# A change to a kernel

A Trainium2 kernel in Tile. Each change is traced through the code before it is run; then its result is given, and at the end why.

## The inputs

From the reference program:

~~~python
D_MODEL = 1024
BATCH = 1
SEQ = 512
DEPTH = 2
N_META = 16
HEAD_DIM = 64
D_MIX = D_MODEL
GROUP_W = D_MIX // 4
N_HEADS = GROUP_W // HEAD_DIM
D_FF = 4 * D_MODEL
RET_CHUNK = 64
GLA_CHUNK = 16
ROPE_BASE = 10000.0
RWKV_DECAY_RANK = 64
RWKV_A_RANK = 64
RWKV_V_RANK = 32
RWKV_G_RANK = 160
S5_CH = 16
S5_GROUPS = GROUP_W // S5_CH
S5_STATE = 64
NORM_EPS = 1e-6
RWKV_LN_EPS = 64e-5
RET_COLS = 4 * GROUP_W
HGRN_COLS = 4 * GROUP_W
RWKV_SPLITS = (GROUP_W, GROUP_W, GROUP_W, RWKV_DECAY_RANK, RWKV_A_RANK, RWKV_G_RANK)
RWKV_COLS = sum(RWKV_SPLITS)
S5_COLS = GROUP_W
N_IN = RET_COLS + HGRN_COLS + RWKV_COLS + S5_COLS
kernel_name = 'hybrid_parallel_heads_ret_hgrn2_rwkv7_s5'
_first_inputs = setup_inputs
_narrow_inputs = setup_inputs
~~~

The reference program's inputs, by name, type and shape:

~~~text
x: float32 [1, 512, 1024]
meta_tokens: float32 [16, 1024]
norm_mix_g: float32 [2, 1024]
w_in: float32 [2, 1024, 3360]
hgrn_lb_logits: float32 [2, 256]
hgrn_norm_g: float32 [2, 64]
rwkv_mu: float32 [2, 1056]
rwkv_w0: float32 [2, 256]
rwkv_w_up: float32 [2, 64, 256]
rwkv_a0: float32 [2, 256]
rwkv_a_up: float32 [2, 64, 256]
rwkv_g_up: float32 [2, 160, 256]
rwkv_k_k: float32 [2, 256]
rwkv_k_a: float32 [2, 256]
rwkv_r_k: float32 [2, 4, 64]
rwkv_ln_w: float32 [2, 256]
rwkv_ln_b: float32 [2, 256]
rwkv_v0: float32 [1, 256]
rwkv_v_down: float32 [1, 256, 32]
rwkv_v_up: float32 [1, 32, 256]
s5_a_re: float32 [2, 16, 64]
s5_a_im: float32 [2, 16, 64]
s5_log_dt: float32 [2, 16]
s5_b_re: float32 [2, 16, 64, 16]
s5_b_im: float32 [2, 16, 64, 16]
s5_c_re: float32 [2, 16, 16, 64]
s5_c_im: float32 [2, 16, 16, 64]
s5_d: float32 [2, 256]
s5_glu_w: float32 [2, 256, 256]
s5_glu_b: float32 [2, 256]
w_out: float32 [2, 1024, 1024]
norm_ffn_g: float32 [2, 1024]
w_ffn_up: float32 [2, 1024, 4096]
w_ffn_down: float32 [2, 4096, 1024]
norm_f_g: float32 [1024]
~~~

## The kernel

This version passes the check below. Parts that the changes do not touch are left out, as marked.

~~~python
import math, contextlib, numpy as np
import concourse.bass as bass
import concourse.tile as tile
from concourse import mybir
F32=mybir.dt.float32; F32R=mybir.dt.float32r; U8=mybir.dt.uint8; I32=mybir.dt.int32
AF=mybir.ActivationFunctionType; ALU=mybir.AluOpType
T=528; NM=16; PADT=48; TP=576
def consts():
    c={}
    c['ident']=np.eye(128,dtype=np.float32)
    c['onesb']=np.kron(np.eye(2),np.ones((64,64))).astype(np.float32)
    s=np.arange(64)
    rho=(s[:,None]<=s[None,:]); al=(s[:,None]<s[None,:])
    c['gmask']=np.tile(np.concatenate([rho,al],1),(2,1)).astype(np.float32)
    m1=(s[:,None]//32==s[None,:]//32)&(s[:,None]%32<16)&(s[None,:]%32>=16)
    c['m1']=np.tile(m1,(2,1)).astype(np.float32)
    rows=np.arange(12)
    c['dmask']=np.repeat((rows[:,None]//4==np.arange(3)[None,:]),64,1).astype(np.float32)
    f=np.arange(128); w=np.arange(64)
    c['hmask']=np.stack([(f[:,None]//(2*m)==w[None,:]//m)&((f[:,None]//m)%2==0) for m in (1,2,4,8,16,32)],1).astype(np.float32)
    c['causal']=(f[:,None]<=f[None,:]).astype(np.float32)
    half=32
# ... lines 23 to 29 left out
    c['cs']=np.stack([cs,sn],1).astype(f32)
    g=np.ones((128,3,8)); e=np.ones((128,3,8))
    for si,(t0,C,L) in enumerate(LSEGS):
        for u in range(2*C):
            for h in range(2):
                p=-(t0+L*(u%C)+np.arange(L)+1.0)*lg[2*(u//C)+h]
                g[:L,si,2*u+h]=np.exp(p); e[:L,si,2*u+h]=64e-6*np.exp(2*p)
    c['gtab']=g.astype(f32); c['etab']=e.astype(f32)
    c['ind']=np.stack([((rows[:,None]%4)//2==a)&(rows[:,None]%2==f[None,:]//64) for a in range(2)],1).astype(np.float32)
    return c
SEGS=((0,3),(3,6),(6,9))
C05=float(np.float32(math.exp(-0.5)))
class Env:
    pass
import heapq, collections
STEP=1; WARM=6500.0; LEAST=3200.0; SWITCH=.092; KEEP=1.5; WCOLS=256; WCOST=.112; WSAFE=.4; FLB=2; NPRE=3; TURNS=10; NPS=[3,3,1,1]
class _Engine:
    def __init__(s,eng,name,sched): s.eng=eng; s.name=name; s.sched=sched
    def __getattr__(s,op):
        f=getattr(s.eng,op)
        def g(*a,**k): s.sched.record(s.name,op,f,a,k)
        return g
class _Op:
    __slots__=("e","op","f","a","k","deps","pre","cost","succ","ready","cols","nbytes","chain","label","pri","order","mode","at")
TICK=10.24/3
def _box(x):
    sh=x.tensor.shape; st=[1]*len(sh)
    for i in range(len(sh)-2,-1,-1): st[i]=st[i+1]*sh[i+1]
    o=x.offset; dims=[(s,n) for s,n in x.ap if n>1 and s]
    hi=o+sum(s*(n-1) for s,n in dims)
    lo=[]; r=o
    for s in st: lo.append(r//s); r%=s
    up=list(lo)
    for s,n in dims:
        d=next((i for i in range(len(st)) if s%st[i]==0 and sh[i]>1),None)
        if d is None or up[d]+s//st[d]*(n-1)>=sh[d]: return (o,hi,None)
        up[d]+=s//st[d]*(n-1)
    return (o,hi,tuple(zip(lo,up)))
def _meet(a,b):
    if a[0]>b[1] or b[0]>a[1]: return False
    if a[2] is None or b[2] is None: return True
    return all(p<=w and v<=q for (p,q),(v,w) in zip(a[2],b[2]))
def _within(a,b):
    if a==b: return True
    if a[2] is None or b[2] is None: return False
    return all(v<=p and q<=w for (p,q),(v,w) in zip(a[2],b[2]))
class Sched:
    def __init__(s,tc):
        s.tc=tc; nc=s.nc=tc.nc
        s.clk={n:.57 for n in ("tensor","vector","scalar","gpsimd","sync")}; s.queue=(.57,0.0); s.recent=[]; s.tiling=(None,None); s.bank={}; s.tag={}; s.idle=None
        s.prev={}; s.tags={}; s.psum=set(); s.done={}; s.label=''; s.pri=None; s.after=set()
        s.start()
        for n in s.clk: setattr(s,n,_Engine(getattr(nc,n),n,s))
    def __getattr__(s,n): return getattr(s.nc,n)
    def start(s): s.ops=[]; s.wr={}; s.rd={}; s.users={}; s.first={}
    def tile(s,pool,pn,shape,dt,name,tag,bufs,psum=False):
        x=pool.tile(shape,dt,name=name,tag=tag,bufs=bufs)
        n=x.tensor.name
        if psum: s.psum.add(n); s.bank[n]=x; s.tag[n]=tag
        s.tags.setdefault((pn,tag),(bufs,[]))[1].append(n)
        return x
    def record(s,e,op,f,a,k):
        o=_Op(); o.e=e; o.op=op; o.mode=o.at=None; o.f=f; o.a=a; o.k=k; o.succ=[]; o.cols=o.nbytes=0; o.ready=0.0; o.chain=None; o.label=s.label; o.pri=s.pri
        if s.pri is not None: s.pri+=1
        out=k["out"] if "out" in k else a[0]
        ins=[x for x in list(a)+list(k.values()) if hasattr(x,"tensor") and x is not out]
        n=1
        for d in out.shape[1:]: n*=d
        price(o,out,ins,n)
        i=len(s.ops); deps=set()
        if op=="matmul":
            t=(out.tensor.name,out.offset)
            if k.get("start"): s.first[t]=i
            else: o.chain=s.first.get(t)
        if op=="matmul" and not k.get("start") or op=="copy_predicated": ins.append(out)
        for x,w in [(y,0) for y in ins]+[(out,1)]:
            t=x.tensor.name
            b=(0,1<<40,((0,1<<40),)) if t in s.psum else _box(x)
            W=s.wr.setdefault(t,[]); R=s.rd.setdefault(t,[])
            for c,j in W:
                if j!=i and _meet(b,c): deps.add(j)
            if w:
                for c,j in R:
                    if j!=i and _meet(b,c): deps.add(j)
                s.wr[t]=[(c,j) for c,j in W if not _within(c,b)]+[(b,i)]
                s.rd[t]=[(c,j) for c,j in R if j==i or not _within(c,b)]
            else: R.append((b,i))
            u=s.users.setdefault(t,[])
            if not u or u[-1]!=i: u.append(i)
            o.ready=max(o.ready,s.done.get(t,0.0))
        o.deps=deps; o.order=s.after-deps; s.ops.append(o)
    def run(s,key,back=False):
        ops=s.ops; N=len(ops)
        clk={e:0.0 for e in s.clk} if back else dict(s.clk); hw,dma=(0.0,0.0) if back else s.queue; mode,place=s.tiling; recent=collections.deque(s.recent); act=sum(x for _,x in recent); idle=[0]*N
        ready={e:[] for e in clk}; late={e:[] for e in clk}
        left=[len(o.succ if back else o.pre) for o in ops]; at=[0.0 if back else o.ready for o in ops]; T=[0.0]*N; Z=[0.0]*N
        push=heapq.heappush; pop=heapq.heappop
        for i,o in enumerate(ops):
            if not left[i]: push(late[o.e],(at[i],i))
        for _ in ops:
            t=1e18
            for x in clk:
                p=late[x]; r=ready[x]
                while p and p[0][0]<=clk[x]:
                    i=pop(p)[1]; push(r,(key[i],i))
                u=clk[x] if r else p[0][0] if p else 1e18
                if u<t: t=u; e=x
            p=late[e]; r=ready[e]
            while p and p[0][0]<=t:
                i=pop(p)[1]; push(r,(key[i],i))
            if e!="tensor" or back: i=pop(r)[1]; o=ops[i]; c=o.cost
            else:
                x=r[0]
                if ops[x[1]].mode!=mode:
                    y=min((y for y in r if y[0]<x[0]+KEEP and ops[y[1]].mode==mode),default=None)
                    if y is not None: x=y
                if x is r[0]: pop(r)
                else: r.remove(x); heapq.heapify(r)
                i=x[1]; o=ops[i]; c=o.cost
                if s.idle is not None:
                    p=clk[e]; n=0
                    while n<32:
                        while recent and recent[0][0]<p-TICK: act-=recent.popleft()[1]
                        if p+WCOST<=t:
                            if act<WARM: recent.append((p,WCOLS)); act+=WCOLS; n+=1
                            p+=WCOST
                            continue
                        while recent and recent[0][0]<t-TICK: act-=recent.popleft()[1]
                        if act>=LEAST: break
                        recent.append((t,WCOLS)); act+=WCOLS; n+=1; t+=WCOST; p=t
                    idle[i]=n
                    if n: mode=(128,128)
                if o.mode!=mode: c+=SWITCH
                elif o.at is not None and o.at!=place: c=c/2+.006
                mode=o.mode; place=o.at
                recent.append((t,o.cols)); act+=o.cols
            T[i]=t
            if o.nbytes:
                clk[e]=t+.06
                if back: hw=max(hw,t)+max(o.cost,o.nbytes/360e3); z=hw+.65
                else: hw=max(hw,t)+o.cost; z=dma=max(dma,hw+(.784 if e=="scalar" else .65))+o.nbytes/360e3
            else:
                z=clk[e]=t+c
            Z[i]=z
            for j,l in (o.pre if back else o.succ):
                if z+l>at[j]: at[j]=z+l
                left[j]-=1
                if not left[j]: push(late[ops[j].e],(at[j],j))
        return T,Z,(clk,(hw,dma),(mode,place),list(recent),idle)
    def flush(s,turns=0):
        ops=s.ops
        last={}
        for (pn,tag),(bufs,names) in s.tags.items(): last.setdefault(pn,[]).extend(names[-bufs:])
        for (pn,tag),(bufs,names) in s.tags.items():
            for q,t in enumerate(names):
                if t not in s.users: continue
                if q>=bufs: before=[names[q-bufs]]
                else: before=last.get(pn-1,[]) if isinstance(pn,int) else []
                mine=set(s.users[t]); old=set(i for x in before for i in s.users.get(x,[])); at=max([s.done.get(x,0.0) for x in before],default=0.0)
                for i in s.users[t]:
                    if not ops[i].deps&mine: ops[i].deps|=old; ops[i].ready=max(ops[i].ready,at)
        for o in ops: o.pre=[(j,lat(ops[j],o)) for j in o.deps]+[(j,-1e9) for j in o.order]
        for i,o in enumerate(ops):
            for j,l in o.pre: ops[j].succ.append((i,l))
        chain=lambda x: [o.pri-1e9 if o.pri is not None else x[i if o.chain is None else o.chain] for i,o in enumerate(ops)]
        best=None; key=list(range(len(ops)))
        def attempt(key,n):
            nonlocal best
            for it in range(n):
                if it: key=chain([-z for z in s.run([-z for z in Z],True)[1]])
                T,Z,state=s.run(key); m=max(Z)
                if best is None or m<max(best[1]): best=T,Z,state
        attempt(key,1)
        if turns:
            best=None; attempt(chain([-z for z in s.run([-z for z in s.run(key)[1]],True)[1]]),turns)
        T,Z,(s.clk,s.queue,s.tiling,s.recent,idle)=best
        for t in s.users: s.done[t]=max(Z[i] for i in s.users[t])
        for k,i in s.keep_warm(T,idle):
            if k is None: o=ops[i]; e=o.e; x=o.f(*o.a,**o.k)
            else: e="tensor"; x=s.nc.tensor.matmul(s.bank[k][:,:WCOLS],s.idle[:,:128],s.idle[:,:WCOLS],start=True,stop=True)
            if e in s.prev: s.tc.add_manual_dep(x.ins,s.prev[e].ins.name,mybir.DependencyInfo(mybir.DependencyClass.NoSync,mybir.DependencyReason.DATA),reason="order")
            s.prev[e]=x
        s.start()
    def keep_warm(s,T,idle):
        ops=s.ops; order=sorted((t,i) for i,t in enumerate(T))
        first={}
        for t,i in order:
            o=ops[i]
            if o.e=="tensor":
                n=(o.k["out"] if "out" in o.k else o.a[0]).tensor.name
                if n not in first: first[n]=t
        free={}
        for (pn,tag),(bufs,names) in s.tags.items():
            if names[0] not in s.psum: continue
            for q,n in enumerate(names):
                if n in first:
                    old=names[q-bufs] if q>=bufs else None
                    free[n]=0.0 if old is None else s.done.get(old,0.0)
        by={}
        for n in free: by.setdefault(s.tag[n],[]).append((first[n],n))
        for x in by.values(): x.sort()
        out=[]; at=dict.fromkeys(by,0)
        for t,i in order:
            if idle[i]:
                for g,x in by.items():
                    while at[g]<len(x) and x[at[g]][0]<t: at[g]+=1
                f,n=min(((free[x[at[g]][1]],x[at[g]][1]) for g,x in by.items() if at[g]<len(x)),default=(1e9,None))
                p=t-WCOST*idle[i]
                for _ in range(idle[i]):
                    if f+WSAFE<=p: out.append((n,i))
                    p+=WCOST
            out.append((None,i))
        return out
AFTER={"vector":.07,"scalar":.05,"tensor":.165,"gpsimd":.0}
WAIT={"vector":.034,"scalar":.035,"tensor":.054,"gpsimd":.079,"sync":.02}
def lat(p,c):
    if p.nbytes: return .92
    if p.e=="tensor" and c.e=="tensor": return 0.0
    return AFTER[p.e]+(.104 if p.e==c.e=="vector" else .092 if p.e==c.e=="scalar" else WAIT[c.e])
def price(o,out,ins,n):
    e=o.e; op=o.op; d=lambda x: math.prod(x.shape[1:])
    if op=="dma_start":
        flat=all(all(p[0]==q[0]*q[1] for p,q in zip(x.ap[1:],x.ap[2:])) for x in (out,ins[0]))
        o.nbytes=4*n*out.shape[0]; o.cost=.457 if flat or out.shape[0]<64 and out.space!=ins[0].space else .63; return
    if e=="tensor":
        up=lambda x: 32 if x<=32 else 64 if x<=64 else 128
        start=lambda x: x.offset//math.prod(x.tensor.shape[1:])
        K=ins[0].shape[0]; M=out.shape[0]; o.mode=(up(K),up(M)); o.at=(start(ins[0]),start(out)) if min(o.mode)<128 else None
        w=.0045+M/1200.0
        if op=="transpose": o.cols=n*K/128.0; o.cost=w
        elif ins[0].dtype==F32R: o.cols=n*K/128.0; o.cost=max(w,n/2250.0+.004)
        else: o.cols=2*n*K/128.0; o.cost=max(2*w,n/600.0+.003)
        return
    ps=any(str(x.space).endswith(bass.MemoryType.PSUM) for x in ins)
    n=max([n]+[d(x) for x in ins])
    if e=="vector":
        if op=="tensor_tensor_scan": o.cost=.06+n*.00213
        elif op=="copy_predicated": o.cost=.06+n*.00143
        elif op=="reciprocal": o.cost=.11+n*.0063
        elif op in ("tensor_scalar","tensor_copy"): o.cost=.115+n*(.00104 if ps else .0006)
        else: o.cost=.135+n*.00103 if ps else .1+n*.00112
    elif e=="scalar": o.cost=.14+n*.00084+.06*(len(ins)>1)
    elif op=="memset": o.cost=.06+n*.00083
    elif o.k.get("op")==ALU.pow: o.cost=.19+.2035*n
    elif op=="tensor_copy": o.cost=.4+n*.00065
    else: o.cost=.37+n*(.00157 if o.k.get("op")==ALU.subtract else .00205)
def c4(x):
    return x.rearrange("p a (c t) -> p a c t",t=64)
def fl2(x):
    return x.rearrange("p u t -> p (u t)")
def fl(x):
    return x.rearrange("p a c t -> p a (c t)")
def head_rsqrt(E,tag,sq,k,nm,mx,t,u):
# ... lines 283 to 285 left out
    for c in range(k):
        for a in range(2):
            nc.tensor.matmul(p[:,c,a],sq[:,a,64*c:64*c+64],E.onesb[:,0::64],start=True,stop=True)
    nc.vector.tensor_scalar(out=t,in0=p.rearrange("p c a h -> p (c a h)"),scalar1=mx,scalar2=None,op0=ALU.max)
    nc.gpsimd.tensor_tensor(out=t,in0=t,in1=E.mhalf[0:64,0:4*k],op=ALU.pow)
    yield
# ... lines 292 to 296 left out
    for a in range(2):
        q=E.ps([128,64*k],f"hq{a}"+nm,tag)
        nc.tensor.matmul(q,E.ind[:4*k,a],u.rearrange("p c t -> p (c t)"),start=True,stop=True)
        r.append(q)
    return r
def tm_norm(E,po,P,eps,nm,center,tg,scale=1.0/64):
# ... lines 303 to 319 left out
def back(E,tag,xs,pt,n,nm):
    t=E.ps([128,n],f"bk{pt}{tag}{nm}",tag)
    for e,P,x in xs:
        E.nc.tensor.transpose(t[:,e:e+P],x[:P,128*pt:128*pt+128],E.ident[:P,:P])
    return t
LSEGS=((0,1,16),(16,2,128),(272,2,128))
def units(x,L):
    return x.rearrange("p a (c t) -> p (a c) t",t=L)
def tmajor(E,tag,src,L,nm):
    U=src.shape[1]
    p=E.ps([L,U,128],"tm"+nm,tag)
    for u in range(U): E.nc.tensor.transpose(p[:,u],src[:,u],E.ident)
    return p
def lin_attn(E,tag,sg,si,AT,Q,K,v,ds,tot,S,scale,eps,tk,tx,ty):
# ... lines 334 to 338 left out
    xf=x.rearrange("p u h d -> p (u h) d")
    if ds is not None:
        nc.gpsimd.tensor_tensor(out=xf,in0=v.rearrange("p u (h d) -> p (u h) d",h=2),in1=ds.unsqueeze(2).to_broadcast([L,2*U,64]),op=ALU.mult)
    yield
    p=E.ps([128,U,64],"kv"+sg,tag)
    for u in range(U):
        if si==2 and u%2: continue
        for hp in range(2):
            q=slice(64*hp,64*hp+64)
            mm(p[q,u],kt[:,u,q],v[:,u,q],start=True,stop=True)
    pv=p.rearrange("p (a c) d -> p a c d",a=2)
    for hp in range(2):
        q=slice(64*hp,64*hp+64)
        if si==0: nc.scalar.copy(S[q,0,:,hp],pv[q,:,0])
        else:
            for c in range(2 if si==1 else 1):
                if tot is None: TT(out=S[q,i0+c+1,:,hp],in0=S[q,i0+c,:,hp],in1=pv[q,:,c],op=ALU.add)
                else:
                    for a in range(2):
# ... lines 358 to 363 left out
    pf=po.rearrange("p u h d -> p (u h) d")
    if ds is None: nc.scalar.copy(xf,pf)
    else: TT(out=xf,in0=pf,in1=xf,op=ALU.add)
    vv=E.sb([128,2*U],"nv"+sg,"nv"+sg[0],1)[:L]
# ... lines 368 to 376 left out
def gated(E,tag,sg,si,x,g,out):
    nc=E.nc
    t0,C,L=LSEGS[si]; U=2*C
    g_,gz=g
    nc.scalar.activation(g_,gz,AF.Tanh,scale=0.5)
    nc.vector.scalar_tensor_tensor(out=g_,in0=g_,scalar=1.0,in1=gz,op0=ALU.add,op1=ALU.mult)
    p=E.ps([128,2,C*L],"bk"+sg,tag)
    for u in range(U): nc.tensor.transpose(p[:,u//C,L*(u%C):L*(u%C)+L],x[:,u].rearrange("p h d -> p (h d)"),E.ident[:L,:L])
    for a in range(2): out(a,t0,C*L,p[:,a],g_[:,a])
    yield
def states(E,tag,sg,S,k):
    if S is None:
        S=E.sb([128,k+1,2,64],f"S{sg}",tag)
        E.nc.gpsimd.memset(S[:,0],0.0)
    else: E.nc.scalar.copy(S[:,0],S[:,k])
    return S
def hgrn(E,load,par,out,layer,tag="hg"):
    nc=E.nc
    TT=nc.vector.tensor_tensor; STT=nc.vector.scalar_tensor_tensor; TS=nc.vector.tensor_scalar; ACT=nc.scalar.activation
    mm=nc.tensor.matmul
    S=E.sb([128,4,2,2,64],f"Sh{layer}","Sh"); nc.gpsimd.memset(S,0.0)
    A={}; Bd={}
# ... lines 399 to 401 left out
    for si,(t0,C,L) in enumerate(LSEGS):
# ... lines 403 to 406 left out
        Q=load("q",si,"h0"); f_=load("f",si,"h1"); v=load("i",si,"h2")
# ... lines 408 to 414 left out
        F=f_
# ... lines 416 to 418 left out
        QK=st("QK","h4")
        nc.gpsimd.tensor_tensor(out=QK,in0=Q,in1=K,op=ALU.mult)
        TT(out=Q,in0=Q,in1=F,op=ALU.mult)
        AT=A[L]; B=Bd[L]
# ... lines 423 to 425 left out
        def bd(m):
            for hp in range(2):
                q=slice(64*hp,64*hp+64)
                nc.scalar.copy(B[q,:,hp].rearrange("p u (b t) -> p u b t",t=m),Qu.rearrange("p u (b z t) -> p u b z t",z=2,t=m)[q,:,:,1])
# ... lines 430 to 432 left out
        while m<L:
            half=m==64; R=64 if half else L; nb=L//(2*m)
            if li: bd(m); yield
            P=E.ps([R,2*U,L//2],f"lv{m}{sg}",tag)
# ... lines 437 to 442 left out
            N=2*n//(2*m)
# ... lines 444 to 457 left out
        def fin(si=si,sg=sg,x=x,n=n):
            yield
            g=(E.sb([128,2,n],"g"+sg,"h1"),load("g",si,"h3"))
            yield from gated(E,tag,sg,si,x,g,lambda a,t0,w,o,g: out(a,t0,w,o,par['ng'],g))
        if si==0: first=fin()
        else:
            if si==1: yield from first
            yield from fin()
def ret(E,load,cs,out,layer,tag="mx"):
    nc=E.nc
    TT=nc.vector.tensor_tensor; STT=nc.vector.scalar_tensor_tensor; ACT=nc.scalar.activation
    mm=nc.tensor.matmul
    S=E.sb([128,4,2,2,64],f"Sr{layer}","s6"); nc.gpsimd.memset(S,0.0)
    for si,(t0,C,L) in enumerate(LSEGS):
# ... lines 472 to 478 left out
        for nm,ta,tb_ in (("q","s1","s2"),("k","s3","s10")):
            qk.append((load(nm,si,ta),load(nm+"s",si,tb_)))
        yield
        vt=E.sb([128,U,128],"tv"+sg,"s8")[:L]
# ... lines 483 to 487 left out
        Q,K=units(qk[0][0],L),units(qk[1][0],L)
        AT=E.sb([L,U,2,L],"AT"+sg,"s5")
        yield
        for u in range(U):
            P=[E.ps([L,L],f"rs{hp}{u}{sg}",tag) for hp in range(2)]
# ... lines 493 to 500 left out
def rwkv(E,load,par,wts,out,layer,vfirst,tag="rw"):
    nc=E.nc
    TT=nc.vector.tensor_tensor; STT=nc.vector.scalar_tensor_tensor; TS=nc.vector.tensor_scalar; ACT=nc.scalar.activation
    mm=nc.tensor.matmul; V=nc.vector
    c3=lambda x:x.rearrange("p a (c t) -> p (a c) t",t=64)
    def dims(i):
        c0,c1=SEGS[i]
        k=c1-c0; sg=f"L{layer}c{c0}"
        def st(shape,nm,tg=None,bufs=1): return E.sb(shape,f"{nm}_{sg}",tg or "R"+nm,bufs)
        return c0,k,64*k,64*c0,sg,4*k,2*k,st
    at=dict(early=0,rest=0,main=0,fin=0); X_={}; Y_={}
    def early():
        for sn in range(len(SEGS)):
# ... lines 514 to 537 left out
            W=st([128,2*k,65],"W")
# ... lines 539 to 549 left out
    def main():
        Zs=None
        for sn in range(len(SEGS)):
# ... lines 553 to 559 left out
            wl=st([128,2*k,1],"wl"); nc.gpsimd.tensor_copy(wl,W[:,:,64:65])
            for hp,q in enumerate(ha):
                STT(out=rv[q,:,1+hp,:],in0=c3(kk)[q],scalar=-1.0,in1=W[q,:,0:64],op0=ALU.mult,op1=ALU.mult)
                TT(out=bv[q,:,hp,:],in0=c3(aa)[q],in1=Wi[q],op=ALU.mult)
            TT(out=rav[:,:,:,0,:],in0=c4(r),in1=W[:,:,1:65].rearrange("p (a c) t -> p a c t",a=2),op=ALU.mult)
            TT(out=kx,in0=kx,in1=g_,op=ALU.mult)
            for hp,q in enumerate(ha): TT(out=bv[q,:,1-hp,:],in0=c3(kx)[q],in1=Wi[q],op=ALU.mult)
            yield
            Gm=st([128,k,4,128],"Gm")
            Gh=Gm.rearrange("p c (a h) t -> p c a h t",h=2)
            Gf=Gm.rearrange("p c h t -> p (c h) t")
            for pt in range(2):
                G=[E.ps([128,k,128],f"G{hp}{pt}{sg}",tag) for hp in range(2)]
# ... lines 573 to 578 left out
            sa=E.scr[layer][c0//3]; sd=E.sd
            for hp,q in enumerate(ha): nc.sync.dma_start(sa[:,hp::2],Gf[q,hp::2,64:128])
            X=st([4*nb,16,16],"X")
            for b in range(4):
# ... lines 583 to 588 left out
            if layer>0:
# ... lines 590 to 604 left out
                TT(out=zv,in0=vf,in1=zv,op=ALU.add)
            for hp,q in enumerate(ha): nc.scalar.copy(rv[q,:,2-hp,:],c3(zv)[q])
            bo=st([128,2,n],"bo")
            for p in range(2):
# ... lines 609 to 657 left out
            A1=st([128,H,64],"A1"); X1=st([128,H,64],"X1"); E2=st([128,H,64],"E2")
            for hp,q in enumerate(ha):
                TT(out=A1[q],in0=Gf[q,hp::2,64:128],in1=E.m1[q].unsqueeze(1).to_broadcast([64,H,64]),op=ALU.mult)
            yield
            Uu=st([128,H,64],"Uu","Rbkp"); Tat=st([128,H,64],"Tat")
            def each(nm,w,x,y):
                px=E.ps([128,H,w],nm+sg,tag)
                for j in range(nb): mm(px[ha[j%2],j//2],x(ha[j%2],j),y(ha[j%2],j//2),start=True,stop=True)
                return px
            nc.scalar.copy(X1,each("px",64,lambda q,j: A1[q,j//2],lambda q,j: Dm[q,j]))
            yield
            DX=st([128,H,32],"DX","Ru"); lo=[slice(64*hp,64*hp+32) for hp in range(2)]; hi=[slice(64*hp+32,64*hp+64) for hp in range(2)]
# ... lines 670 to 687 left out
            for c in range(k):
                S=E.ps([128,2,64],f"S{c}{sg}",tag)
                for pt in range(2):
                    for q in ha: mm(S[q,pt],Tat[q,2*c+pt],Zs[q,c,pt],start=True,stop=True)
                for hp,q in enumerate(ha): TT(out=tav[q,c,:,64*hp:64*hp+64],in0=S[q],in1=Uu[q,2*c:2*c+2],op=ALU.add)
                yield
                zp=E.ps([128,2,64],f"zp{c}{sg}",tag)
# ... lines 695 to 708 left out
                if r0 or c==k-1:
                    P=r0+64
                    xs.append((64*(c+1)-P,P,tm_norm(E,[x[:P] for x in po],P,64e-5,f"rw{c}{sg}",True,tag)))
                yield
            Y_[sn]=(xs,bo); at["main"]=sn+1
    def fin():
        for sn in range(len(SEGS)):
            nc.label=f'rf{sn}'
            c0,k,n,o0,sg,nb,H,st=dims(sn)
# ... lines 718 to 736 left out
def dve_exp(nc,out,x,w):
    V=nc.vector
    k,r,ki=w
    V.tensor_scalar(out=r,in0=x,scalar1=-87.0,scalar2=88.0,op0=ALU.max,op1=ALU.min)
    V.tensor_scalar(out=k,in0=r,scalar1=LOG2E,scalar2=12582912.0,op0=ALU.mult,op1=ALU.add)
    V.tensor_scalar(out=k,in0=k,scalar1=12582912.0,scalar2=None,op0=ALU.subtract)
# ... lines 743 to 751 left out
def dve_sincos(nc,s,c,x,w):
    V=nc.vector
# ... lines 754 to 756 left out
    P=2*math.pi
# ... lines 758 to 775 left out
def cmul(V,or_,oi,ar,ai,br,bi,t):
    V[0].tensor_tensor(out=or_,in0=ar,in1=br,op=ALU.mult)
    V[0].tensor_tensor(out=t[0],in0=ai,in1=bi,op=ALU.mult)
    V[1].tensor_tensor(out=oi,in0=ar,in1=bi,op=ALU.mult)
    V[1].tensor_tensor(out=t[1],in0=ai,in1=br,op=ALU.mult)
    V[0].tensor_tensor(out=or_,in0=or_,in1=t[0],op=ALU.subtract)
    V[1].tensor_tensor(out=oi,in0=oi,in1=t[1],op=ALU.add)
NCH=132
def s5_small(E,sb,lre,lim,ldt):
    nc=E.nc; V=nc.vector
    def st(nm,dt=F32): return sb([128,16],"s5"+nm,"s5"+nm,1,dt)
    TT=lambda o,a,b,op: V.tensor_tensor(out=o,in0=a,in1=b,op=op)
# ... lines 788 to 803 left out
    for j in range(9):
        c2,s2=(ph,mag) if j==0 else (st(f"c2{j}"),st(f"s2{j}"))
        V.scalar_tensor_tensor(out=s2,in0=s,scalar=2.0,in1=c,op0=ALU.mult,op1=ALU.mult)
        TT(c2,c,c,ALU.mult); TT(t0,s,s,ALU.mult); TT(c2,c2,t0,ALU.subtract)
        us.append((c2,s2)); c,s=c2,s2
    return dict(a=(ar,ai),z=(zr,zi),m4=m4,u4=us[2:])
HG=4
MATS=(("CT",[128,2,4,2,64],"s5"),("WN",[128,2,4,2,64],"s6"),("M1",[128,4,2,64],"s7"),("P",[128,2,4,132],"s8"))
def s5_mats(E,sb,sm,bc,l,hf,tag="mx"):
# ... lines 813 to 815 left out
    def st(nm,sh,tg): return sb(sh,nm+sg,tg)
    sh=[128,HG,16]
    tm_=st("tm",[128,2,HG,16],"s0"); t=(tm_[:,0],tm_[:,1])
    W=[st("Wr",[128,HG,7,16],"s1"),st("Wi",[128,HG,7,16],"s2")]
    for x in W: G.memset(x[:,:,4:],0.0)
    br,bi,cr,ci=[bc[:,i,bs] for i in range(4)]
    B=lambda x: x[:,sl].unsqueeze(2).to_broadcast(sh)
# ... lines 823 to 832 left out
    C=[st("Cr",[128,HG,4,16],"s3"),st("Ci",[128,HG,4,16],"s10")]
# ... lines 834 to 838 left out
    CT=st("CT",[128,2,HG,2,64],"s5"); WN=st("WN",[128,2,HG,2,64],"s6"); M1=st("M1",[128,HG,2,64],"s7")
# ... lines 840 to 858 left out
    H=st("H",[64,HG,2,16],"s11"); nc.scalar.copy(H.rearrange("p g a c -> p g (a c)"),p)
# ... lines 860 to 864 left out
    P=st("P",[128,2,HG,NCH],"s8")
    G.memset(P[:,0,:,0:1],1.0); G.memset(P[:,1,:,0:1],0.0)
    tb=st("tb",[128,2,HG,64],"s11")
    b=1; j=0
    while b<NCH:
        w=min(b,NCH-b)
        u=[x[:,sl].unsqueeze(2).to_broadcast([128,HG,w]) for x in sm['u4'][j]]
        cmul(M_,P[:,0,:,b:b+w],P[:,1,:,b:b+w],P[:,0,:,:w],P[:,1,:,:w],u[0],u[1],[tb[:,0,:,:w],tb[:,1,:,:w]])
# ... lines 873 to 875 left out
def s5(E,sm,bc,par,wts,out,l,mats=None,tag="mx"):
    nc=E.nc; V=nc.vector; mm=nc.tensor.matmul; ACT=nc.scalar.activation; G=nc.gpsimd
    TT=V.tensor_tensor; STT=V.scalar_tensor_tensor
    du=E.s5d[l]
    for hf in range(2):
        sg=f"s{l}{hf}"; nc.label=f"s5{hf}"
        sl=slice(8*l+HG*hf,8*l+HG*hf+HG); bs=slice(HG*hf,HG*hf+HG)
        def st(nm,sh,tg): return E.sb(sh,nm+sg,tg)
        if mats is None: CT,WN,M1,P=yield from s5_mats(E,E.sb,sm,bc,l,hf)
        else:
            CT,WN,M1,P=[st(nm,sh,tg) for nm,sh,tg in MATS]
            for x,y in zip((CT,WN,M1,P),mats[hf]): nc.sync.dma_start(x,y)
        yield
        U=st("U",[128,HG,NCH],"s10")
# ... lines 890 to 893 left out
        M=lambda x,gt: x[:,gt].rearrange("p a c -> p (a c)")
        I=[st("Ir",[128,HG,NCH],"s11"),st("Ii",[128,HG,NCH],"s12")]
# ... lines 896 to 902 left out
        J=[st("Jr",[128,HG,NCH],"s1"),st("Ji",[128,HG,NCH],"s2")]; t=st("tt",[128,HG,NCH],"s3")
# ... lines 904 to 910 left out
        Y=I
# ... lines 912 to 914 left out
        X=[st("Xr",[128,HG,NCH+1],"s1"),st("Xi",[128,HG,NCH+1],"s2")]
# ... lines 916 to 958 left out
D=1024; KT=8; FF=4096
_PCOLS={}
def _layout():
    off=0
    for l in range(2):
        for nm,w in (("nmg",8),("nfg",8),("mu",9),("w0",2),("a0",2),("k_k",2),("k_a",2),("r_k",2),("ln_w",2),("ln_b",2),("v0",2),("lbl",2),("ng",1),("d",2),("glub",2)):
            _PCOLS[nm,l]=(off,w); off+=w
    _PCOLS["fg",0]=(off,8); off+=8
    return off
NPAR=_layout()
def _pack_params(I,np):
    P=np.zeros((128,NPAR),np.float32)
    cols=lambda v:v.reshape(-1,128).T
    def put(nm,l,a):
        o,w=_PCOLS[nm,l]; P[:a.shape[0],o:o+a.shape[1]]=a
    for l in range(2):
# ... lines 975 to 981 left out
        put("ng",l,np.tile(I['hgrn_norm_g'][l],2).reshape(128,1))
    put("fg",0,cols(I['norm_f_g']))
    return P
_CC={}
def _pack_consts(np):
    c=consts(); off=0; parts=[]
    for nm in c:
        if nm=="cs": continue
        a=c[nm]; w=int(np.prod(a.shape[1:]))
        _CC[nm]=(off,a.shape); off+=w
        b=np.zeros((128,w),np.float32); b[:a.shape[0]]=a.reshape(a.shape[0],w)
        parts.append(b)
    return np.ascontiguousarray(np.concatenate(parts,1))
def _inputs(I,np):
    I={k:np.asarray(v) for k,v in I.items()}
    A={}
# ... lines 998 to 1022 left out
    A['s5b']=bc.reshape(128,4,2,128).transpose(2,0,1,3).reshape(2,128,512)
    return {k:np.ascontiguousarray(v) for k,v in A.items()}
PROJ="wa k r v s hq hf hi g0 g1 rq rk rv hg rg".split()
WORD=[[[int(z) for z in x] for x in y.split()] for y in "6 02 4,6 02 4".split(",")]
FIRST=3
def _tiles():
    at=dict(wa=2816,k=2304,v=2560,r=2048,g0=2944,s=3104,hq=1024,hf=1280,hi=1536,hg=1792,rq=0,rk=256,rv=512,rg=768)
    return [at[n]+128*i for n in PROJ if n!="g1" for i in range(1 if n in ("wa","g0") else 2)]
HALF=((0,272),(272,528))
RWP=dict(wa=(6,1,128),k=(2,2,128),v=(4,2,128),r=(0,2,128),g0=(7,1,128),g1=(8,1,32))
def build(tc,A,o_ap):
    nc=Sched(tc)
    V=nc.vector; ACT=nc.scalar.activation; mm=nc.tensor.matmul
    TT=V.tensor_tensor; STT=V.scalar_tensor_tensor; TS=V.tensor_scalar
    E=Env(); E.nc=nc
    with tc.tile_pool(name="kp",bufs=1) as kp, tc.tile_pool(name="ps",bufs=1,space=bass.MemoryType.PSUM) as pp:
        np_=[0]; nps=dict(zip(("hv","rw","hg","mx"),NPS))
        def ps(shape,nm,tag):
            t=nc.tile(pp,'ps',[128,512],F32,nm,tag,nps[tag],True)
            n=1
            for s in shape[1:]: n*=s
            v=t[:shape[0],:n]
            if len(shape)==3: v=v.rearrange("p (a b) -> p a b",a=shape[1])
            if len(shape)==4: v=v.rearrange("p (a b c) -> p a b c",a=shape[1],b=shape[2])
            return v
        E.ps=ps
        def keep(shape,nm,tag=None,bufs=1,dt=F32): return nc.tile(kp,'kp',shape,dt,nm,tag or nm,bufs)
        def pooled(pool):
            np_[0]+=1; q=np_[0]; return lambda shape,nm,tag,bufs=1,dt=F32: nc.tile(pool,q,shape,dt,nm,tag,bufs)
        class Weights:
            def __init__(s,jobs,n):
                s.p=[(src[:,4*i:4*i+4],m) for src,m in jobs for i in range(src.shape[1]//4)]
                s.at_={}; s.raw={}; s.hl={}; s.at=0; s.n=0
                for j in range(n): s.load(j)
            def load(s,j):
                if j<len(s.p):
                    src,m=s.p[j]
                    s.at_[j]=len(nc.ops); s.raw[j]=keep([128,4,m],f"wr{j}","wraw",3)
                    nc.sync.dma_start(s.raw[j],src)
            def ahead(s):
                j=s.n; s.n+=1
                if j<len(s.p):
                    m=s.p[j][1]; raw=s.raw.pop(j)
                    if j<len(s.p)-8: hi=keep([128,4,m],f"wh{j}","whi",3,F32R); lo=keep([128,4,m],f"wl{j}","wlo",3,F32R)
                    else: hi,lo=[x[:,:4*m].rearrange("p (a m) -> p a m",a=4) for x in pair(f"w{j}","x")]
                    ACT(hi,raw,AF.Copy)
                    V.tensor_tensor(out=lo,in0=raw,in1=hi.bitcast(F32),op=ALU.subtract)
                    s.hl[j]=(hi,lo)
                    if j: s.load(j+2)
            def take(s,n=2):
                while s.n<s.at+3: s.ahead()
                j=s.at; s.at+=n
                return j
        def heavy(w,xs,n0,n1,nm,m=128,order=range(8),step=STEP,last=False):
            q=ps([m,n1-n0],"p"+nm,"hv")
            order=list(order)
            for i,k in enumerate(order):
                if w+i//4>=WS.n: WS.ahead()
                xh,xl=xs[k]; hi,lo=WS.hl[w+k//4]; j=k%4
                mm(q,hi[:,j],xh[:,n0:n1],start=i==0,stop=False)
                mm(q,hi[:,j],xl[:,n0:n1],start=False,stop=False)
                mm(q,lo[:,j],xh[:,n0:n1],start=False,stop=i==len(order)-1)
                if last and i%4==3: WS.hl.pop(w+i//4); WS.ahead()
                if step and i%step==step-1: yield
            return q
        def part(w,i,xs,ks,n0,n1,nm,last):
            q=ps([128,n1-n0],"p"+nm,"hv")
            for j,k0 in enumerate(ks):
                hi,lo=WS.hl[w+j]
                for k in range(2):
                    xh,xl=xs[k0+k]; c=2*k+i
                    mm(q,hi[:,c],xh[:,n0:n1],start=j+k==0,stop=False)
                    mm(q,hi[:,c],xl[:,n0:n1],start=False,stop=False)
                    mm(q,lo[:,c],xh[:,n0:n1],start=False,stop=j+1==len(ks) and k==1)
                    if last and k==1: WS.hl.pop(w+j); WS.ahead()
            return q
        def together(*g):
            g=[[x,None,''] for x in g]
            while g:
                for x in list(g):
                    while x[1] is None or x[1]():
                        nc.label=x[2]
                        try: x[1]=next(x[0])
                        except StopIteration: g.remove(x); break
                        x[2]=nc.label
        def now(g):
            while True:
                try: next(g)
                except StopIteration as e: return e.value
        def split(src,hi,lo,scale=None,eng=None):
            if scale is None:
                ACT(hi,src,AF.Copy)
                (eng or V).tensor_tensor(out=lo,in0=src,in1=hi.bitcast(F32),op=ALU.subtract)
            else:
                ACT(hi,src,AF.Copy,scale=scale)
                STT(out=lo,in0=src,scalar=scale,in1=hi.bitcast(F32),op0=ALU.mult,op1=ALU.subtract)
        def pair(nm,tag,pool=None):
            return tuple(nc.tile(pool or kp,'p'+tag,[128,T],F32R,f"x{s}{nm}",tag+s,8) for s in "hl")
        class Stat:
            def __init__(s,nm,sb,t0=0,t1=T):
                s.nm=nm; s.acc=None; s.sb=sb; s.n=0; s.t0=t0; s.w=t1-t0
                s.bs=88 if s.w==T else 128; s.nb=s.w//s.bs; s.tg="" if s.w>256 else str(t0)
            def add(s,x):
                q=s.sb([128,s.w],f"sq{s.nm}",f"sq{s.tg}",2); s.n+=1
                if s.nm=="n0" and s.n%2==0: nc.gpsimd.tensor_tensor(out=q,in0=x,in1=x,op=ALU.mult)
                else: ACT(q,x,AF.Square)
                if s.acc is None: s.acc=q
                else:
                    a=s.sb([128,s.w],f"sa{s.nm}",f"sa{s.tg}",2)
                    TT(out=a,in0=s.acc,in1=q,op=ALU.add); s.acc=a
# ... lines 1133 to 1150 left out
        def pc(nm,l):
            o,w=_PCOLS[nm,l]; return par[:,o:o+w]
# ... lines 1153 to 1155 left out
        E.scr=[[nc.dram_tensor(f"sa{l}{i}",[64,12,64],F32,kind="Internal").ap() for i in range(3)] for l in range(2)]
        E.sd=nc.dram_tensor("sd",[2,12,64,64],F32,kind="Internal").ap()
        E.s5d=[[nc.dram_tensor(f"s5d{l}{i}",[256,4,NCH],F32,kind="Internal").ap() for i in range(2)] for l in range(2)]
        E.zd=[]
        for l in range(2):
            d={}
            for nm,m,w in [("wa",128,1),("k",128,2),("v",128,2),("r",128,2),("g0",128,1),("g1",32,1)]+[("h"+c,128,2) for c in "qfig"]+[("r"+c,128,2) for c in ("q","k","v","g","qs","ks")]:
                d[nm]=nc.dram_tensor(f"zd{nm}{l}",[m,w,T],F32,kind="Internal").ap()
# ... lines 1164 to 1172 left out
        hD=nc.dram_tensor("hD",[D,T],F32,kind="Internal").ap()
        X=[]
        with tc.tile_pool(name="ip",bufs=1) as ip:
# ... lines 1176 to 1196 left out
        def drv(nm,l,src,a,b):
            o,w=_PCOLS[src,l]
            t=keep([128,w],f"{nm}{l}"); TS(out=t,in0=par[:,o:o+w],scalar1=a,scalar2=b,op0=ALU.mult,op1=ALU.add)
            return t
# ... lines 1201 to 1228 left out
        for l in range(2):
            O=[None]*KT
            with contextlib.ExitStack() as es:
                mps=contextlib.ExitStack()
                mp=mps.enter_context(tc.tile_pool(name=f"mp{l}",bufs=1))
# ... lines 1234 to 1238 left out
                def zs(w,nm):
                    zn[0]+=1
                    return early([128,w],nm,f"hh{zn[0]%2}")
                def proj(dst,m=128,perm=False):
                    w=WS.take()
                    for (n0,n1) in HALF:
                        p=yield from heavy(w,X,n0,n1,f"i{l}_{w}_{m}_{n0}",m,last=n0>0)
                        if perm:
                            TT(out=dst[:,:,n0//4:n1//4],in0=p.rearrange("p (n s) -> p s n",s=4),in1=rstd[:m,n0:n1].rearrange("p (n s) -> p s n",s=4),op=ALU.mult)
                        else:
                            if l==0 and w<2*NPRE: nc.scalar.copy(dst[:,n0:n1],p); p=dst[:,n0:n1]
                            V.tensor_tensor(out=dst[:,n0:n1],in0=p,in1=rstd[:m,n0:n1],op=ALU.mult)
# ... lines 1251 to 1253 left out
                def shifted(nm,a,mi,m=128):
                    t=zs(1+T,f"zs{l}{mi}")
                    nc.gpsimd.memset(t[:m,0:1],0.0)
                    yield from proj(t[:m,1:],m)
                    d=early([128,T],f"zl{l}{mi}","hh2")
                    ACT(d[:m],t[:m,:T],AF.Copy,scale=rp[l]['mu'][:m,mi:mi+1])
                    STT(out=d[:m],in0=t[:m,1:],scalar=rp[l]['omu'][:m,mi:mi+1],in1=d[:m],op0=ALU.mult,op1=ALU.add)
                    nc.sync.dma_start(zd[nm][:,a],d[:m])
                def loader(zd_,pre):
                    def load(nm,c0,tg,two=1,m=128):
                        k=3; n=64*k; o0=64*c0
                        t=sb([m,2,k,64] if two else [m,n],f"{pre}{nm}{l}c{c0}",tg)
                        v=fl(t) if two else t
                        lead=max(PADT-o0,0)
                        if lead: nc.gpsimd.memset(v[:,:,:lead] if two else v[:,:lead],0.0)
                        src=zd_[nm][:,:,o0+lead-PADT:o0+n-PADT]
                        nc.sync.dma_start(v[:,:,lead:] if two else v[:,lead:],src if two else src[:,0])
                        return t
                    return load
                def lload(pre):
                    def load(nm,si,tg):
                        t0,C,L=LSEGS[si]
                        t=sb([128,2,C*L],f"{pre}{nm}z{l}c{si}",tg)
                        nc.sync.dma_start(t,zd[pre+nm][:,:,t0:t0+C*L])
                        return t
                    return load
                def seg(o0,n):
                    a=max(PADT-o0,0)
                    return a, o0+a-PADT, n-a
                def odst(kt):
                    if O[kt] is None: O[kt]=pair(f"o{l}{kt}","x")
                    return O[kt]
                OF={}; sn=[0]
                EARLY={4:336,5:336,2:272,3:272}
                def stage(kt,t0,w):
                    if t0>=EARLY.get(kt,0):
                        sn[0]+=1
                        return sb([128,256],f"of{l}s{sn[0]}",f"ofr{kt//2}")[:,:w]
                    if kt not in OF: OF[kt]=early([128,T],f"of{l}{kt}",f"hh{kt+2}")
                    return OF[kt][:,t0:t0+w]
                def put(kt,f,t0,w):
                    def do():
                        oh,ol=odst(kt)
                        split(f,oh[:,t0:t0+w],ol[:,t0:t0+w],eng=nc.gpsimd)
                    do()
                def out_rw(pt,o0,n,s2,pg):
                    a,t0,w=seg(o0,n)
                    f=stage(4+pt,t0,w)
                    TT(out=f,in0=s2[:,a:a+w],in1=pg[:,a:a+w],op=ALU.mult)
                    put(4+pt,f,t0,w)
                def mk_out(k0):
                    def out_m(pt,t0,w,o,sc,g):
                        f=stage(k0+pt,t0,w)
                        STT(out=f,in0=o,scalar=sc,in1=g,op0=ALU.mult,op1=ALU.mult)
                        put(k0+pt,f,t0,w)
                    return out_m
                def out_s5(pt,q,y):
                    STT(out=q,in0=q,scalar=1.0,in1=y,op0=ALU.add,op1=ALU.mult)
                    v=q.rearrange("p (t n) -> p t n",t=4)
                    oh,ol=odst(6+pt)
                    oh=oh.rearrange("p (n t) -> p t n",t=4); ol=ol.rearrange("p (n t) -> p t n",t=4)
                    ACT(oh,v,AF.Copy,scale=.25)
                    STT(out=ol,in0=v,scalar=.25,in1=oh.bitcast(F32),op0=ALU.mult,op1=ALU.subtract)
                done=set()
                def g_proj(names):
                    for nm in names:
# ... lines 1320 to 1334 left out
                        done.add(nm)
                def ld(pre): return loader({k[len(pre):]:v for k,v in zd.items() if k.startswith(pre)},pre)
                def s5_all():
                    bc=None
                    if l==0:
                        bc=early([128,4,8,16],f"bc{l}","hh3"); nc.after={WS.at_[14]}; nc.sync.dma_start(bc,A['s5b'][l].rearrange("p (i g c) -> p i g c",i=4,g=8)); nc.after=set()
                    wts['glu']=A['glu'][l]
                    yield from s5(E,E.sm5,bc,sp[l],wts,out_s5,l,E.s5m if l else None)
                    done.add("S5")
# ... lines 1344 to 1359 left out
                def wout(g,each=None):
                    nc.label=f'wo{g[0]}'
                    for u in range(4):
                        w=WS.take(len(g))
                        for i in range(2):
                            m=2*u+i
                            for (n0,n1) in halves:
                                p=part(w,i,O,g,n0,n1,f"o{l}_{g[0]}_{m}_{n0}",last=i==1 and n1==T)
                                TT(out=h[m][:,n0:n1],in0=p,in1=h[m][:,n0:n1],op=ALU.add)
                            if each: each(m)
                for g in WORD[l][:-1]: wout(g)
                mps.close()
                fp=es.enter_context(tc.tile_pool(name=f"fp{l}",bufs=1))
# ... lines 1373 to 1375 left out
                def x2(m):
                    X2.append(pair(f"f{l}{m}","y",fp))
                    split(h[m][:,t0:],X2[m][0][:,t0:],X2[m][1][:,t0:],scale=pc("nfg",l)[:,m:m+1])
                    st2.add(h[m][:,t0:])
                wout(WORD[l][-1],x2)
                r2=st2.rstd(squared=True)
                def mats1():
                    bc=sb([128,4,8,16],"bc1","bc"); nc.sync.dma_start(bc,A['s5b'][1].rearrange("p (i g c) -> p i g c",i=4,g=8))
                    E.s5m=[]
                    for hf in range(2):
                        ts=yield from s5_mats(E,sb,E.sm5,bc,1,hf)
                        d=[nc.dram_tensor(f"s5m{nm}{hf}",sh,F32,kind="Internal").ap() for nm,sh,tg in MATS]
                        for x,y in zip(d,ts): nc.sync.dma_start(x,y)
                        E.s5m.append(d)
                side=mats1() if l==0 else iter(())
                def final(i):
                    n0,n1=ends[i]
                    rstd=st3[i].rstd(r=sb([128,T],f"rl{i}","rl",2))
                    for k in range(0,KT,2):
                        t_=sb([128,2,n1-n0],f"out{k}{i}","out",4)
                        for j in range(2):
                            STT(out=t_[:,j],in0=h[k+j][:,n0:n1],scalar=pc("fg",0)[:,k+j:k+j+1],in1=rstd[:,n0:n1],op0=ALU.mult,op1=ALU.mult)
                        nc.sync.dma_start(o_ap[128*k:128*k+256,n0-NM:n1-NM].rearrange("(a p) t -> p a t",a=2),t_)
# ... lines 1399 to 1401 left out
                for b in range(4):
# ... lines 1403 to 1417 left out
                    G=[[(m,halves)] for m in range(KT)]
# ... lines 1419 to 1441 left out
                X=Xn
                if l:
                    nc.flush()
def kernel(**inputs):
# ... lines 1446 to 1450 left out
    A=_inputs(inputs,_np)
    nc=_bacc.Bacc("TRN2",target_bir_lowering=False,num_devices=1)
    arrays={}; aps={}
    for n,a in A.items():
        arrays[f"in_{n}"]=a
        aps[n]=nc.dram_tensor(f"in_{n}",a.shape,_mybir.dt.from_np(a.dtype),kind="ExternalInput").ap()
    o=nc.dram_tensor("out_0",(D,T-NM),_mybir.dt.float32,kind="ExternalOutput").ap()
# ... lines 1458 to 1463 left out
~~~

## The check

Each version is built for the chip and then run in the instruction-level simulator with its race detector on. The run must end, and the outputs must be finite and agree with the reference within bounds. A version can fail by a data race, a semaphore race, a deadlock, NaN or inf, wrong values, a read of memory that it has not written, or a refusal by the build. The simulator fills memory that was never written with NaN and refuses most reads of bytes that still belong to an earlier tile. Tile gives a tile its slot at its first write; tiles of one tag take their slots in the order in which the code first writes them, while other ready work may be reordered; a deadlock over slots is found when the kernel is built. The race detector takes semaphore waits and drains, with what follows from them, as order. Queue order serves between TensorE's matmuls and transposes, except in the row-tile case below; on another engine it does not order a compute instruction's write after an earlier compute instruction's read, whatever the distance. It also counts as data races, when nothing orders them, two engines on one PSUM bank and 32-partition quadrant, reads included; two matmuls from different row tiles of one tiling mode into one bank and quadrant; and two Pool instructions in which different Q7 cores both read or both write the same 16 partitions, the cores being counted from each operand's start partition. A wait on an engine's compute instruction covers its earlier compute instructions. Most reads of SBUF or PSUM bytes last written under another tensor's name are refused, padding included.

## Change 1, to the kernel above

~~~diff
--- before.py
+++ after.py
@@ -42,7 +42,7 @@
 class Env:
     pass
 import heapq, collections
-STEP=1; WARM=6500.0; LEAST=3200.0; SWITCH=.092; KEEP=1.5; WCOLS=256; WCOST=.112; WSAFE=.4; FLB=2; NPRE=3; TURNS=10; NPS=[3,3,1,1]
+STEP=1; WARM=6500.0; LEAST=3500.0; SWITCH=.1; DRAIN=.05; KEEP=3.0; WCOLS=256; WCOST=.112; WSAFE=.4; FLB=2; NPRE=3; TURNS=10; NPS=[3,3,1,1]
 class _Engine:
     def __init__(s,eng,name,sched): s.eng=eng; s.name=name; s.sched=sched
     def __getattr__(s,op):
@@ -143,24 +143,27 @@
                 if ops[x[1]].mode!=mode:
                     y=min((y for y in r if y[0]<x[0]+KEEP and ops[y[1]].mode==mode),default=None)
                     if y is not None: x=y
+                o=ops[x[1]]
+                if o.at is not None and o.mode==mode and o.at==place:
+                    y=min((y for y in r if y[0]<x[0]+KEEP and ops[y[1]].mode==mode and ops[y[1]].at!=place),default=None)
+                    if y is not None: x=y
                 if x is r[0]: pop(r)
                 else: r.remove(x); heapq.heapify(r)
                 i=x[1]; o=ops[i]; c=o.cost
+                if o.mode!=mode: c+=SWITCH+(DRAIN if place is not None else 0.0)
                 if s.idle is not None:
-                    p=clk[e]; n=0
+                    p=clk[e]; n=0; w=WCOLS*max(o.mode[0],64)/128.0; d=WCOST if o.at is None else WCOST/2+.002
                     while n<32:
                         while recent and recent[0][0]<p-TICK: act-=recent.popleft()[1]
-                        if p+WCOST<=t:
-                            if act<WARM: recent.append((p,WCOLS)); act+=WCOLS; n+=1
-                            p+=WCOST
+                        if p+d<=t:
+                            if act<WARM: recent.append((p,w)); act+=w; n+=1
+                            p+=d
                             continue
                         while recent and recent[0][0]<t-TICK: act-=recent.popleft()[1]
                         if act>=LEAST: break
-                        recent.append((t,WCOLS)); act+=WCOLS; n+=1; t+=WCOST; p=t
+                        recent.append((t,w)); act+=w; n+=1; t+=d; p=t
                     idle[i]=n
-                    if n: mode=(128,128)
-                if o.mode!=mode: c+=SWITCH
-                elif o.at is not None and o.at!=place: c=c/2+.006
+                if o.mode==mode and o.at is not None and o.at!=place: c=c/2+.006
                 mode=o.mode; place=o.at
                 recent.append((t,o.cols)); act+=o.cols
             T[i]=t
@@ -206,7 +209,9 @@
         for t in s.users: s.done[t]=max(Z[i] for i in s.users[t])
         for k,i in s.keep_warm(T,idle):
             if k is None: o=ops[i]; e=o.e; x=o.f(*o.a,**o.k)
-            else: e="tensor"; x=s.nc.tensor.matmul(s.bank[k][:,:WCOLS],s.idle[:,:128],s.idle[:,:WCOLS],start=True,stop=True)
+            else:
+                K,M,p,q=i; e="tensor"
+                x=s.nc.tensor.matmul(s.bank[k][q:q+M,:WCOLS],s.idle[p:p+K,:M],s.idle[p:p+K,:WCOLS],start=True,stop=True)
             if e in s.prev: s.tc.add_manual_dep(x.ins,s.prev[e].ins.name,mybir.DependencyInfo(mybir.DependencyClass.NoSync,mybir.DependencyReason.DATA),reason="order")
             s.prev[e]=x
         s.start()
@@ -218,26 +223,23 @@
             if o.e=="tensor":
                 n=(o.k["out"] if "out" in o.k else o.a[0]).tensor.name
                 if n not in first: first[n]=t
-        free={}
-        for (pn,tag),(bufs,names) in s.tags.items():
-            if names[0] not in s.psum: continue
-            for q,n in enumerate(names):
-                if n in first:
-                    old=names[q-bufs] if q>=bufs else None
-                    free[n]=0.0 if old is None else s.done.get(old,0.0)
-        by={}
-        for n in free: by.setdefault(s.tag[n],[]).append((first[n],n))
-        for x in by.values(): x.sort()
-        out=[]; at=dict.fromkeys(by,0)
+        bufs,names=next(x for (pn,tag),x in s.tags.items() if tag=="hv" and x[1][0] in s.psum)
+        banks=[]
+        for q,n in enumerate(names):
+            if n in first: banks.append((first[n],0.0 if q<bufs else s.done.get(names[q-bufs],0.0),n))
+        banks.sort()
+        out=[]; at=0
         for t,i in order:
             if idle[i]:
-                for g,x in by.items():
-                    while at[g]<len(x) and x[at[g]][0]<t: at[g]+=1
-                f,n=min(((free[x[at[g]][1]],x[at[g]][1]) for g,x in by.items() if at[g]<len(x)),default=(1e9,None))
-                p=t-WCOST*idle[i]
-                for _ in range(idle[i]):
-                    if f+WSAFE<=p: out.append((n,i))
-                    p+=WCOST
+                while at<len(banks) and banks[at][0]<t: at+=1
+                K,M=[max(x,64) for x in ops[i].mode]; d=WCOST if K==M==128 else WCOST/2+.002; p=t-d*idle[i]
+                x=banks[at:at+128//K]
+                if M==128 and K==64 and len(x)<2: x=[]
+                for j in range(idle[i]):
+                    if x:
+                        first_,f,n=x[j%len(x)]
+                        if f+WSAFE<=p: out.append((n,(K,M,K*(j%len(x)),M*(j//len(x)%(128//M)))))
+                    p+=d
             out.append((None,i))
         return out
 AFTER={"vector":.07,"scalar":.05,"tensor":.165,"gpsimd":.0}
~~~

### Trace

1. The diff, hunk by hunk.
- Constants: `LEAST`, `SWITCH`, `KEEP` change and `DRAIN` is new. All are numbers of the cost model.
- `run`, pick: a second choice prefers a ready TensorE op of the same `mode` at another `at` (tile position). This alters the TensorE issue order.
- `run`, cost: the filler weight `w` and duration `d` now follow the op's mode, and `if n: mode=(128,128)` is removed.
- `flush`: the filler matmul becomes `s.bank[k][q:q+M,:WCOLS]` from `s.idle[p:p+K,:M]` and `s.idle[p:p+K,:WCOLS]`.
- `keep_warm`: fillers go only into PSUM tiles of tag `hv` (3 slots, `NPS[0]`), with K and M at least 64, alternating over up to two upcoming tiles.

2. Filler operands. `WCOLS=256` fp32 columns take 1 KiB and fit one bank. The partitions p..p+K lie in 0:128, and the earlier filler read `s.idle[:,:WCOLS]` over all 128, so the new reads are a subset of those bytes. The line that fills `s.idle` is left out. Both operands start at p in {0,64} and the output at q in {0,64}, which are legal tile positions.

3. Filler indices, with n_j = `x[j%len(x)]`, p=`K*(j%len(x))`, q=`M*(j//len(x)%(128//M))`.
- K=128, M=128: x has one tile, p=0, q=0, as before.
- K=128, M=64: one tile, p=0, q=0,64,0,... These are column tiles of one row tile.
- K=64, M=128: two tiles are required. j=0 gives (A,p0), j=1 gives (B,p64), j=2 gives (A,p0), and j=31 gives (B,p64).
- K=64, M=64, two tiles: (A,0,0), (B,64,0), (A,0,64), (B,64,64), repeating.
- K=64, M=64, one tile: p=0 always and q alternates.
Within one burst every tile has a single row tile, so no burst conflicts with itself.

4. Across bursts: can one tile receive both row tiles? `x=banks[at:at+128//K]` slides with `at`. Take the list A,B,C sorted by first real use.
- Burst 1, `at` on A and K=64: fillers go to A from rows 0:64 and to B from rows 64:128.
- The first real matmul on A is issued, and `while ... banks[at][0]<t: at+=1` moves to B.
- Burst 2, K=64: j=0 goes to B from rows 0:64.
B then holds writes from row tile 64 and from row tile 0, columns 0:256. With M equal in both bursts the mode is the same, and the quadrants overlap: all four for M=128, and q=0 against q=0 for M=64. The gate `f+WSAFE<=p` passes B in burst 2 if it passed in burst 1, since p only grows.

5. What orders the two writes to B? `add_manual_dep(... NoSync ...)` fixes issue order only. Tile gives two TensorE instructions queue order, and the check does not accept that across row tiles. The Trainium skill, PSUM — Partial Sum Buffer, states that different row tiles cannot use one bank at once and that software must synchronise them. An indirect order can still exist, because a wait on a TensorE instruction covers its earlier ones. Between the bursts lies at least the first `heavy` matmul on A. If some engine waits on a TensorE instruction issued after the burst 1 filler, and TensorE then waits on that engine before burst 2, the pair is ordered. Burst 2 precedes an op that TensorE was idle for, and that op's own wait comes after the fillers. So the order must come from an earlier op between the bursts. The mode must change twice in that interval, (64,·) to (128,128) and back, with work from several mixers interleaved. A round trip through VectorE or ScalarE is likely there but no line guarantees it. The case stays open as possible.

6. Filler against the real use of the same tile. `heavy` and `part` write `q` with K=128 and start on the first matmul (`start=i==0` in `heavy`, `start=j+k==0` in `part`), which clears the written-bits of the bank on the quadrants they write and overwrites. The readers take only `[:m,:n]`, all written by the real group. Mode (128,128) differs from the 64-row modes. The `m=32` projection has mode (128,32) in the cost model and a single row tile. Fillers precede `first[n]` in issue order, since `banks[at][0]>=t` and they are appended before op i. With equality, op i is the first use itself. No open accumulation group is cleared.

7. Slot order and deadlock. A filler is the first write of its tile and takes the slot. Previously only the next tile of a tag was touched, and now B may be touched while A is still ahead. B is names[q], and needs a free slot, in the model that of names[q-3]. The gate demands `s.done[names[q-3]]+WSAFE<=p`, so every user of that tile ends, in model time, before the filler. Each engine's order is the model's start order, so those users depend on nothing queued behind the filler. If A is gated out and B passes, B is written before A. B waits for any free slot while A's predecessor is still live. Live then are names[q-2]'s slot holder and A's predecessor. B takes the slot the model freed, and A later takes the one its predecessor frees, whose users precede A's first use through `deps|=old`. Three slots suffice and no cycle forms.

8. Slot reuse across tiles. A 64-row filler on a new tile follows the release of the old tile, which waits on the old tile's PSUM reader. That reader waited on the last real matmul, and that wait covers the old fillers. The pair is closed by that chain.

9. The new pick, same mode and other `at`. Candidates come from the ready heap, so `deps` hold. A PSUM tile is boxed whole, `b=(0,1<<40,...)`, so all writes to one tile keep program order. `mm(p[q,u],kt[:,u,q],...)` uses column tiles of one row tile. In `each`, `mm(px[ha[j%2],j//2],x(ha[j%2],j),...)` pairs rows 0:64 with partitions 0:64 and rows 64:128 with partitions 64:128, which are different quadrants. The `G` and `rs` products use one tile per `hp`. Interleaving ops of different tiles touches different banks. The lines between are partly left out.

10. Build errors. `next(x for ... if tag=="hv" and x[1][0] in s.psum)` raises if `flush` runs before any `hv` tile exists. The only printed flush is `if l: nc.flush()`, after all `heavy` calls, and others may be left out. In `flush`, `K,M,p,q=i` unpacks the four-tuple from `keep_warm`. `place` starts as None from `s.tiling`, and `DRAIN` handles that case.

11. Weighing. No fault is certain on every schedule. The riskiest access is the filler into tile B from rows 0:64 after one from rows 64:128 (steps 4 and 5). It needs two K=64 bursts of one mode on either side of an `hv` first use, with B already free at burst 1, and no engine round trip between them. While projections stream, TensorE has ready work and idles little. When it idles often, `at` stands still. At each advance a long `heavy` group and mixer ops with their waits usually intervene. There are hundreds of `hv` tiles, so the race remains a real risk. The forecast is a narrow pass, with a PSUM row-tile race as the alternative.

Verdict before the run: it passes the check (chance of passing: 57 in 100).

### Result

The version failed with a data race.

~~~text
PsumBankConflict: PSUM bank conflict (core 0): PE WRITE(po1_6_1_16_9480) and the earlier PE WRITE(po1_6_1_16_9480) both use PSUM bank 1, partitions 0-31, and nothing orders them: the earlier instruction is PE instruction #8509 and engine PE is only synchronized with PE instructions through #8499. PSUM collision: two Tensor Engine matmuls from different row tiles (stationary operands at SBUF partitions 64 and 0, tiling mode 64x128) write the same PSUM bank quadrant (partitions 0-127 and 0-127) without ordering. The PE array runs different row tiles of one tiling mode concurrently; on trn2 this is NRT error 1004 (PSUM_COLLISION) at 4 or more fp32 columns per matmul and silently wrong sums at 1-2 columns.
Prior Instruction I-14981 :  PE Matmult out=[dt.float32@po1_6_1_16_9480_set:[[512, 128], [1, 256]]] in=[dt.bfloat16@zero_65_set+16384:[[256, 64], [1, 256]], dt.bfloat16@zero_65_set+16384:[[256, 64], [1, 128]]] start_tensor_calc=True stop_tensor_calc=True tile_size=(64, 128) tile_position=(64, 0) ldweights=False  update:S[PE_49]+=2
Current Instruction I-15006 :  PE Matmult out=[dt.float32@po1_6_1_16_9480_set:[[512, 128], [1, 256]]] in=[dt.bfloat16@zero_65_set:[[256, 64], [1, 256]], dt.bfloat16@zero_65_set:[[256, 64], [1, 128]]] start_tensor_calc=True stop_tensor_calc=True tile_size=(64, 128) tile_position=(0, 0) ldweights=False 
~~~

## Trying a fix

Step 4 found this fault: `po1_6_1_16_9480` was second in one burst's `x` (stationary operand at partition 64) and first in a later one (partition 0), mode 64x128. No round trip covered #8509, since PE was synchronized only through #8499. Each tile needs one lasting row tile.

~~~diff
--- before.py
+++ after.py
@@ -239,5 +239,5 @@
                     if x:
                         first_,f,n=x[j%len(x)]
-                        if f+WSAFE<=p: out.append((n,(K,M,K*(j%len(x)),M*(j//len(x)%(128//M)))))
+                        if f+WSAFE<=p: out.append((n,(K,M,K*((at+j%len(x))%(128//K)),M*(j//len(x)%(128//M)))))
                     p+=d
             out.append((None,i))
~~~

The row tile now follows the parity of the tile's place in `banks`, so when `at` advances a tile keeps partition 0 or 64, while two neighbours still alternate. With K=128 the row stays 0. Filler count, order and targets do not change, so slots carry no new risk. What remains is a later fault hidden behind this stop, such as one from the new pick in left-out lines, or a tile used in two flushes; both look unlikely. Chance of passing: 86 in 100.

The patched version passed the check.

The run confirms that the parity of a tile's place in `banks` cures the fault; the patched version was not run on a chip. It adds no wait and gives up no filler or neighbour overlap. "Each tile needs one lasting row tile" is too strong, since a wait between the two writes would also serve. Places are recounted at each flush, so a tile used in two could still change rows. The new pick was not tested alone.

## Why change 1 failed

Step 4 has the sequence. The rule that decides is the one it meets in step 5, in the message and in the Trainium skill, PSUM — Partial Sum Buffer: row tiles of one mode need synchronisation on a shared bank and quadrant. Before the change fillers used `s.idle[:,:128]` over all 128 rows, so queue order served.

On a chip, overlapping 256-column writes raise error 1004. The preceding tile's first matmul, likely full-array, lies between these two; whether that separates them was not run.

The trace in hindsight. Step 4 derived the exact sequence, row 64 then row 0 into B. Steps 5 and 11 discounted it on an order that no line supplies: "A round trip through VectorE or ScalarE is likely".

Step 11 assumed "a long `heavy` group" at each advance. `part` also allocates `hv` tiles, and with `WORD` group `6` it issues 2×3 = 6 matmuls per tile. Only the first of them is needed to move `at`, so step 5's "first `heavy` matmul on A" is too narrow.

Step 5's "Burst 2 precedes an op that TensorE was idle for" is false in general. The branch after `if act>=LEAST: break` adds fillers with `t+=d` without any idle gap, and `LEAST` rose from 3200 to 3500. So step 11's "TensorE has ready work and idles little" does not rule fillers out. Its "`at` stands still" did not hold here either: the two fillers stand on either side of an advance of `at`.

With every advance of `at` a fresh chance and no wait in `keep_warm`, the bank conflict on B was the forecast the steps supported.

To carry over. Where a matmul's row tile is chosen from a tile's position in a sliding window, follow one PSUM tile as the window moves and check that its row tile stays fixed. If it changes within one tiling mode, the two writes share a bank and quadrant, and no wait, drain or chain of waits orders them, forecast the bank conflict.
